# A change to a kernel

A Trainium2 kernel in Tile for eight cores. Each change is traced through the code before it is run; then its result is given, and at the end why.

## The inputs

From the reference program:

~~~python
D_MODEL = 1024
BATCH = 1
SEQ = 1024
DEPTH = 1
PLE_DIM = 256
GDN_HEADS = 4
GDN_HEAD_DIM = 128
GDN_WIDTH = GDN_HEADS * GDN_HEAD_DIM
GDN_CONV = 4
GDN_CHUNK = 64
SB_HEADS = 8
SB_HEAD_DIM = 64
SB_WIDTH = SB_HEADS * SB_HEAD_DIM
SB_BLOCK = 128
D_MIX = GDN_WIDTH + SB_WIDTH
IN_COLS = 4 * GDN_WIDTH + 2 * GDN_HEADS + 3 * SB_WIDTH
N_GROUPS = 8
EXPERTS_PER_GROUP = 8
N_EXPERTS = N_GROUPS * EXPERTS_PER_GROUP
TOP_K = 2
D_EXPERT = D_MODEL // 4
MOE_BLOCK = 128
EPS = 1e-6
kernel_name = 'hybrid_gdn_stickbreak_hmoe_block'
_drawn_inputs = setup_float32
def setup_float32(seed: int = 0) -> dict:
    key = jax.random.key(0)
    ks = jax.random.split(key, 22)
    f32 = jnp.float32
    def normal(k, shape, scale):
        return jax.random.normal(k, shape, f32) * scale
    def gain(k, shape):
        return 1.0 + 0.02 * jax.random.normal(k, shape, f32)
    return {
        'x': normal(ks[0], (BATCH, SEQ, D_MODEL), 1.0),
        'p': normal(ks[1], (DEPTH, BATCH, SEQ, PLE_DIM), 1.0),
        'ln_mix': gain(ks[2], (DEPTH, D_MODEL)),
        'w_in': normal(ks[3], (DEPTH, D_MODEL, IN_COLS), D_MODEL ** -0.5),
        'conv_w': normal(ks[4], (DEPTH, GDN_CONV, 3 * GDN_WIDTH), GDN_CONV ** -0.5),
        'a_log': jnp.log(jax.random.uniform(ks[5], (DEPTH, GDN_HEADS), f32, 1.0, 16.0)),
        'dt_bias': normal(ks[6], (DEPTH, GDN_HEADS), 0.1),
        'gdn_norm_w': gain(ks[7], (DEPTH, GDN_HEAD_DIM)),
        'sb_norm_w': gain(ks[8], (DEPTH, SB_HEAD_DIM)),
        'w_out': normal(ks[9], (DEPTH, D_MIX, D_MODEL), D_MIX ** -0.5),
        'ln_moe': gain(ks[10], (DEPTH, D_MODEL)),
        'w_router_group': normal(ks[11], (DEPTH, D_MODEL, N_GROUPS), D_MODEL ** -0.5),
        'b_router_group': normal(ks[12], (DEPTH, N_GROUPS), 0.01),
        'w_router_expert': normal(ks[13], (DEPTH, D_MODEL, N_EXPERTS), D_MODEL ** -0.5),
        'b_router_expert': normal(ks[14], (DEPTH, N_EXPERTS), 0.01),
        'w_expert_gate': normal(ks[15], (DEPTH, N_EXPERTS, D_MODEL, D_EXPERT), D_MODEL ** -0.5),
        'w_expert_up': normal(ks[16], (DEPTH, N_EXPERTS, D_MODEL, D_EXPERT), D_MODEL ** -0.5),
        'w_expert_down': normal(ks[17], (DEPTH, N_EXPERTS, D_EXPERT, D_MODEL), D_EXPERT ** -0.5),
        'ln_ple': gain(ks[18], (DEPTH, D_MODEL)),
        'w_ple_gate': normal(ks[19], (DEPTH, D_MODEL, D_MODEL), D_MODEL ** -0.5),
        'w_ple_proj': normal(ks[20], (DEPTH, PLE_DIM, D_MODEL), PLE_DIM ** -0.5),
        'ln_final': gain(ks[21], (D_MODEL,)),
    }
def setup_float32(seed=0):
    import zlib
    import numpy as np
    out = dict(_drawn_inputs(seed))
    spreads = {}
    factors = {'a_log': 5.089,
     'dt_bias': 8.0,
     'gdn_norm_w': 5.471,
     'sb_norm_w': 3.176,
     'ln_moe': 3.077,
     'b_router_group': 6.598,
     'b_router_expert': 6.183,
     'ln_ple': 8.0,
     'ln_final': 2.748}
    for name, (base, spread) in spreads.items():
        noise = np.random.default_rng([zlib.crc32(name.encode()), seed]).standard_normal(out[name].shape)
        drawn = base * np.exp(spread * noise) if base else spread * noise
        out[name] = jnp.asarray(drawn.astype(out[name].dtype))
    for name, factor in factors.items():
        out[name] = (out[name] * factor).astype(out[name].dtype)
    return out
def setup_inputs():
    return {k: jnp.asarray(v).astype(jnp.bfloat16) for k, v in setup_float32(0).items()}
~~~

## The kernel

This version passes the check below. Parts that the changes do not touch are left out, as marked.

~~~python
import ml_dtypes
import numpy as np
import concourse.bass as bass
from concourse import mybir
from concourse.libnrt import PhysicalAddress, get_dma_mask_from_physical, logical_to_physical_core_id
F32 = mybir.dt.float32
F32R = mybir.dt.float32r
BF = mybir.dt.bfloat16
FP = mybir.dt.float16
I32 = mybir.dt.int32
U32 = mybir.dt.uint32
A = mybir.ActivationFunctionType
OP = mybir.AluOpType
AX = mybir.AxisListType
GROUPS = [list(range(8))]
P = 128
C = 192
# ... lines 18 to 23 left out
POOL = [mybir.EngineType.Pool]
# ... lines 25 to 31 left out
def _route(arm, rank):
    phys = logical_to_physical_core_id(arm.logical - arm.logical % 8 + rank, arm.node_id_4)
    return PhysicalAddress.from_phys(phys, node_id=arm.node_id_4)
def _engines(mask):
    return bin(mask).count("1")
def _send_all(tc, cc, sem, outs, sends):
    for arm in tc.SwitchCoreId(POOL, n=128):
        me = arm.logical % 8
        for rank, dst, src in sends(me):
            to = _route(arm, rank)
            cc.remote_dma(
                dst,
                src,
                remote_sem=sem,
                pid=to.pnc,
                routing_id=to.rid,
                dma_engine_mask=get_dma_mask_from_physical(arm.pa.phys, to.phys),
            )
        total = 0
        for s in range(8):
            n = sum(1 for rank, _, _ in sends(s) if rank == me)
            total += n * _engines(get_dma_mask_from_physical(_route(arm, s).phys, arm.pa.phys))
        if total:
            cc.wait_inc(sem, total, acquire=outs)
def _send_fused(tc, cc, sem, outs, sends):
# ... lines 57 to 61 left out
    for arm in tc.SwitchCoreId(POOL, n=128):
        me = arm.logical % 8
        pieces = {}
        for rank, dst, src in sends(me):
            to = _route(arm, rank)
            pieces.setdefault(masks(arm, me, rank), []).append(([src], [bass.Dst(dst, rid=to.rid, pnc=to.pnc, write_sem=sem.sem)]))
        cc.remote_dma_fused([bass.RemoteDMATransfer(dma_engine_mask=m, pieces=p) for m, p in pieces.items()])
# ... lines 69 to 72 left out
        if total:
            cc.wait_inc(sem, total, acquire=outs)
def _constants():
# ... lines 76 to 103 left out
    pid = np.zeros((8, P, 2), np.float32)
# ... lines 105 to 107 left out
def kernel(tc, ins, outs):
# ... lines 109 to 112 left out
    mm = nc.tensor.matmul
    act = nc.scalar.activation
    tt = nc.vector.tensor_tensor
    stt = nc.vector.scalar_tensor_tensor
    ts = nc.vector.tensor_scalar
# ... lines 118 to 121 left out
    pid = nc.sync.partition_id()
# ... lines 123 to 128 left out
    def after(later, earlier):
        tc.add_manual_dep(
# ... lines 131 to 133 left out
            reason="table order",
# ... lines 135 to 137 left out
        r.append(act(o, o, A.Exp, scale=-0.5))
# ... lines 139 to 149 left out
    with es:
        cp = es.enter_context(tc.tile_pool(name="consts", bufs=1))
        carry = es.enter_context(tc.tile_pool(name="carry", bufs=1))
        pa = ExitStack()
        early = ExitStack()
        sm = pa.enter_context(tc.tile_pool(name="sm", bufs=1))
        ring = pa.enter_context(tc.tile_pool(name="ring", bufs=2))
        b3 = pa.enter_context(tc.tile_pool(name="b3", bufs=3))
# ... lines 158 to 168 left out
        def one(nm, dt=F32, w=512):
# ... lines 170 to 197 left out
        nc.sync.dma_start(out=cwb[0:64, 0, :], in_=conv[:, bass.ds(pid * 64, 64)].rearrange("t c -> c t"))
        nc.sync.dma_start(out=cwb[64:128, 0, :], in_=conv[:, bass.ds(pid * 64 + 512, 64)].rearrange("t c -> c t"))
        nc.sync.dma_start(out=cwb[0:64, 1, :], in_=conv[:, bass.ds(pid * 64 + 1024, 64)].rearrange("t c -> c t"))
        pidt = carry.tile([P, 2], F32, name="pidt")
        nc.sync.dma_start(out=pidt[:], in_=pidc[bass.ds(pid, 1), :, :].rearrange("o p c -> (o p) c"))
        hv = sm.tile([P, 2], BF, name="hv")
        nc.sync.dma_start(out=hv[:, 0:1], in_=ins["a_log"][0, bass.ds(h, 1)].partition_broadcast(P))
        nc.sync.dma_start(out=hv[:, 1:2], in_=ins["dt_bias"][0, bass.ds(h, 1)].partition_broadcast(P))
# ... lines 206 to 210 left out
        wload(nc.sync, 128, pid * 64 + 1024, 64)
        wload(nc.sync, 192, pid * 64 + 3080, 64)
        wload(nc.sync, 256, pid * 64 + 2056, 64)
        wload(nc.sync, 320, pid * 64 + 2568, 64)
# ... lines 215 to 217 left out
        nc.sync.dma_start(out=nw[:, 0:128], in_=ins["gdn_norm_w"][0, :].partition_broadcast(P))
        nc.sync.dma_start(out=nw[:, 128:192], in_=ins["sb_norm_w"][0, :].partition_broadcast(P))
        xo = carry.tile([P, 1024], BF, name="xo", tag="xo")
        nc.sync.dma_start(out=xo[:], in_=x[bass.ds(pid * 128, P), :])
        cb2 = cp.tile([P, C + 9 * P + 32], BF, name="cb2")
        nc.sync.dma_start(out=cb2[:], in_=bfc[:, 4 * P :])
        wr = carry.tile([P, 8, 72], BF, name="wr", tag="wr")
        nc.sync.dma_start(out=wr[:, :, 0:8], in_=ins["w_router_group"][0, :, :].rearrange("(k p) n -> p k n", p=P))
        nc.sync.dma_start(out=wr[:, :, 8:72], in_=ins["w_router_expert"][0, :, :].rearrange("(k p) n -> p k n", p=P))
        br = carry.tile([P, 72], BF, name="br")
        nc.sync.dma_start(out=br[:, 0:8], in_=ins["b_router_group"][0, :].partition_broadcast(P))
        nc.sync.dma_start(out=br[:, 8:72], in_=ins["b_router_expert"][0, :].partition_broadcast(P))
        lns = carry.tile([P, 3, 8], BF, name="lns")
        for i, nm in enumerate(("ln_moe", "ln_ple")):
            nc.sync.dma_start(out=lns[:, i, :], in_=ins[nm][0, :].rearrange("(k p) -> p k", p=P))
        nc.sync.dma_start(out=lns[:, 2, :], in_=ins["ln_final"][:].rearrange("(k p) -> p k", p=P))
# ... lines 234 to 237 left out
        iotaC = cb2[:, 0:C]
        sel = [cb2[0:16, C + e * P : C + (e + 1) * P] for e in range(9)]
        iota8 = cb2[:, C + 9 * P + 24 : C + 9 * P + 32]
        wgu = [None] * 8
        wdn = [None] * 8
        def load_expert(pool, e):
            if pool is None:
                wf = wo[:].rearrange("p a b -> p (a b)")
# ... lines 246 to 250 left out
            nc.sync.dma_start(out=g[:, :, 0:256], in_=ins["w_expert_gate"][0, e, :, :].rearrange("(k p) n -> p k n", p=P))
            nc.sync.dma_start(out=g[:, :, 256:512], in_=ins["w_expert_up"][0, e, :, :].rearrange("(k p) n -> p k n", p=P))
            nc.sync.dma_start(out=d[:, :, :], in_=ins["w_expert_down"][0, e, :, :].rearrange("(k p) n -> p k n", p=P))
# ... lines 254 to 258 left out
        def wsplit(eng, a, n, cpy):
            W32 = wa.tile([P, 8, n], F32, name=f"W32_{a}", tag=f"W32{a % 256 // 128}")
            eng.tensor_tensor(out=W32[:], in0=WA[:, :, a : a + n], in1=ln64[:].unsqueeze(2).to_broadcast([P, 8, n]), op=OP.mult)
# ... lines 262 to 265 left out
            eng.tensor_tensor(out=Wl[:, :, a : a + n], in0=W32[:], in1=Wh[:, :, a : a + n], op=OP.subtract)
# ... lines 267 to 279 left out
        def row_scales(half):
# ... lines 281 to 285 left out
            tt(out=rhl[:, 1, s], in0=rs[:, s], in1=rhl[:, 0, s], op=OP.subtract)
            rbp = one(f"rbp{half}")
            for b in range(4):
                for i in range(2):
                    mm(rbp[:, b * P : (b + 1) * P], lhsT=rhl[:, i, 4 * half + b : 4 * half + b + 1].to_broadcast([P, P]), rhs=id16, start=i == 0, stop=i == 1)
# ... lines 291 to 294 left out
        for k in range(8):
            act(Wh[:, k, 0:P], WA[:, k, 0:P], A.Copy, scale=ln64[:, k : k + 1])
            stt(out=Wl[:, k, 0:P], in0=WA[:, k, 0:P], scalar=ln64[:, k : k + 1], in1=Wh[:, k, 0:P], op0=OP.mult, op1=OP.subtract)
# ... lines 298 to 313 left out
        def conv_half(j, n, np_):
# ... lines 315 to 317 left out
            for i in range(1, 4):
                stt(out=y[0:np_, o : o + 512], in0=u[0:np_, o + i : o + i + 512], scalar=cwf[0:np_, j, i : i + 1], in1=y[0:np_, o : o + 512], op0=OP.mult, op1=OP.add)
            silus.append(act(y[0:np_, o : o + 512], y[0:np_, o : o + 512], A.Silu))
# ... lines 321 to 335 left out
        cc = pa.enter_context(
            tc.collective(replica_groups=GROUPS, shared_outs=[Qr[:], Kr[:], Vr[:], Sr[:], recvS[:], recvG[:]], sems=5)
        )
        def half_to_pair(dst, src, a):
            def sends(me):
                o = 64 * (me % 2)
                return [(r, dst[o : o + 64, :], src[a : a + 64, 512 * (r % 2) : 512 * (r % 2) + 512]) for r in (me ^ 1, me)]
            return sends
        sq_, sk_ = half_to_pair(Qr, ys[0], 0), half_to_pair(Kr, ys[0], 64)
        _send_all(tc, cc, cc.sems[0], [Qr[:], Kr[:]], lambda me: sk_(me)[:1] + sq_(me)[:1] + sk_(me)[1:] + sq_(me)[1:])
        rsoh = sm.tile([P, 4], F32, name="rsoh")
        tt(out=rsoh[:], in0=rs[:, 4:8], in1=rs[:, 0:4], op=OP.subtract)
        stt(out=rsoh[:], in0=rsoh[:], scalar=pidt[:, 1:2], in1=rs[:, 0:4], op0=OP.mult, op1=OP.add)
        nc.vector.tensor_scalar_mul(out=rsoh[:], in0=rsoh[:], scalar1=1.0 / 64)
        TM = sm.tile([P, 4, 130], F32, name="TM")
        for b in range(4):
            ps = sml(f"tm{b}", F32, 130)
            for k in range(8):
                for W, hl in ((Wh, 0), (Wl, 1)):
                    mm(ps[:], lhsT=xT[:, k, bass.ds(todd * 512 + b * P, P)], rhs=W[:, k, 384:514], start=(k == 0 and hl == 0), stop=(k == 7 and hl == 1))
# ... lines 356 to 359 left out
        def expo(o, i, f=A.Exp, **kw):
            r = act(o, i, f, **kw)
            after(r, tables)
            exps.append(r)
# ... lines 364 to 372 left out
        ts(out=ta[:], in0=TM[:, :, 129], scalar1=dtb[:], scalar2=None, op0=OP.add)
# ... lines 374 to 378 left out
        stt(out=g[:], in0=ta[:], scalar=0.0, in1=tn[:], op0=OP.max, op1=OP.add)
        ts(out=g[:], in0=g[:], scalar1=ea[:], scalar2=-1.0, op0=OP.mult, op1=OP.mult)
# ... lines 381 to 388 left out
        tt(out=glm[:], in0=gc[:, 4:8], in1=gc[:, 0:4], op=OP.subtract)
        expo(glm[:], glm[:])
        bg = sm.tile([P, 4], F32, name="bg")
        tt(out=bg[:], in0=beta[:], in1=egc[:, 0:4], op=OP.mult)
        def bc4(ap):
            return ap.unsqueeze(1).to_broadcast([P, 4, P])
# ... lines 395 to 399 left out
        for j, src in ((1, Kr), (0, Qr)):
            sq = t2(f"sq{j}", "Bq", F32R)
            act(sq[:], src[:], A.Square)
# ... lines 403 to 408 left out
            stt(out=kn[:], in0=src[:], scalar=128.0**-0.5 if j == 0 else 1.0, in1=rn[:], op0=OP.mult, op1=OP.mult)
            nrm.append(kn)
# ... lines 411 to 414 left out
        for b in range(4):
            mm(gbp[:, b * P : (b + 1) * P], lhsT=g[:, b : b + 1].to_broadcast([P, P]), rhs=Ucum, start=True, stop=True)
        DT = t2("DT", "F")
        for b in range(4):
            ts(out=DT[:, b * P : (b + 1) * P], in0=gbp[:, b * P : (b + 1) * P], scalar1=gc[:, b : b + 1], scalar2=0.0, op0=OP.subtract, op1=OP.min)
# ... lines 420 to 422 left out
        tt(out=v4(DT), in0=v4(DT), in1=bc4(smask), op=OP.mult)
        bhl = sm.tile([P, 2, 4], FP, name="bhl")
        nc.vector.tensor_copy(out=bhl[:, 0, :], in_=beta[:])
        tt(out=bhl[:, 1, :], in0=beta[:], in1=bhl[:, 0, :], op=OP.subtract)
        bbp = sml("bbp")
        for b in range(4):
            for i in range(2):
                mm(bbp[:, b * P : (b + 1) * P], lhsT=bhl[:, i, b : b + 1].to_broadcast([P, P]), rhs=id16, start=i == 0, stop=i == 1)
        Bm = t2("Bm", "A")
        tt(out=Bm[:], in0=bbp[:], in1=DT[:], op=OP.mult)
        DTi = t2("DTi", "G")
        nc.gpsimd.tensor_tensor(out=v4(DTi), in0=v4(DT), in1=bc4(id32), op=OP.add)
# ... lines 435 to 439 left out
        tt(out=LT[:], in0=kkp[:], in1=Bm[:], op=OP.mult)
# ... lines 441 to 443 left out
        for nm, tag, lvs in (("LTa", "kbv", (1, 2, 3, 4)), ("LTc", "Wc", (5, 6))):
            t = sm.tile([P, len(lvs), 512], FP, name=nm, tag=tag)
            for i, lv in enumerate(lvs):
                LTb[lv] = t[:, i, :]
        XT = t1("XT0")
        tt(out=v4(XT), in0=v4(LTh), in1=bc4(MT[0]), op=OP.mult)
        tt(out=v4(XT), in0=bc4(id16), in1=v4(XT), op=OP.subtract)
# ... lines 451 to 458 left out
        for lv in range(1, 7):
# ... lines 460 to 475 left out
            tt(out=Xn[:], in0=zp[:], in1=X[:], op=OP.add)
# ... lines 477 to 480 left out
        tt(out=LTl[:], in0=LT[:], in1=LTh[:], op=OP.subtract)
        ix = t2("ix", "A")
        tt(out=v4(ix), in0=bc4(id16), in1=v4(X), op=OP.subtract)
# ... lines 484 to 489 left out
        tt(out=R1[:], in0=ix[:], in1=rp[:], op=OP.subtract)
# ... lines 491 to 495 left out
        tt(out=TT[:], in0=rt[:], in1=XT[:], op=OP.add)
# ... lines 497 to 505 left out
        silus.append(act(sz[:], TM[:, :, 0:128], A.Silu))
# ... lines 507 to 509 left out
        _send_all(tc, cc, cc.sems[1], [Vr[:]], half_to_pair(Vr, ys[1], 0))
# ... lines 511 to 516 left out
        for b in range(4):
            s = slice(b * P, (b + 1) * P)
            act(kbv[:, b * 256 : b * 256 + 128], ktp[:, s], A.Copy, scale=bg[:, b : b + 1])
            ts(out=kd[:, s], in0=ktp[:, s], scalar1=glm[:, b : b + 1], scalar2=None, op0=OP.mult)
# ... lines 521 to 525 left out
        tt(out=qkd[:], in0=kqp[:], in1=DTi[:], op=OP.mult)
# ... lines 527 to 555 left out
        for b in range(4):
            s = slice(b * P, (b + 1) * P)
            stt(out=AT[:, s], in0=id32, scalar=egc[:, 4 + b : 5 + b], in1=ap_[:, s], op0=OP.mult, op1=OP.subtract)
        def step(nm, b, S):
            ps = sml(f"{nm}p{b}", F32, 128)
            s = slice(b * P, (b + 1) * P)
            mm(ps[:], lhsT=AT[:, s], rhs=S, start=True, stop=True)
            Sn = sm.tile([P, P], F32, name=f"{nm}{b}")
            tt(out=Sn[:], in0=ps[:], in1=Bs[:, s], op=OP.add)
            return Sn
        S = Bs[:, 0:P]
        for b in range(1, 4):
            S4 = step("Sz", b, S)
            S = S4[:]
        _send_all(tc, cc, cc.sems[2], [Sr[:]], lambda me: [(me ^ 1, Sr[:], S4[:])])
# ... lines 571 to 574 left out
        tt(out=GT[:], in0=qg[:], in1=gp_[:], op=OP.subtract)
# ... lines 576 to 580 left out
        ts(out=S0[:], in0=Sr[:], scalar1=pidt[:, 1:2], scalar2=None, op0=OP.mult)
        S = S0[:]
        for b in range(4):
            s = slice(b * P, (b + 1) * P)
            mm(ot[:, s], lhsT=GT[:, s], rhs=S, start=False, stop=True, skip_group_check=True)
            if b < 3:
                Sn = step("S", b, S)
                S = Sn[:]
# ... lines 589 to 593 left out
        tt(out=og[:], in0=ot[:], in1=sz[:].rearrange("p b c -> p (b c)"), op=OP.mult)
# ... lines 595 to 598 left out
        ts(out=nwf[:, 0:128], in0=nw[:, 0:128], scalar1=1.0, scalar2=None, op0=OP.mult)
        ts(out=nwf[:, 128:192], in0=nw[:, 128:192], scalar1=1.0, scalar2=None, op0=OP.mult)
        mg = t2("mg", "Bq")
        for b in range(4):
            s = slice(b * P, (b + 1) * P)
            stt(out=mg[:, s], in0=og[:, s], scalar=ro[:, b : b + 1], in1=nwf[:, 0:128], op0=OP.mult, op1=OP.mult)
# ... lines 605 to 610 left out
        tt(out=sendG[:, :, 128:256], in0=v4(gtp), in1=sendG[:, :, 0:128], op=OP.subtract)
# ... lines 612 to 615 left out
        for n in range(2):
# ... lines 617 to 621 left out
            stt(out=Qs[64:128, s], in0=qk[0:64, :], scalar=0.125, in1=Qs[0:64, s], op0=OP.mult, op1=OP.subtract)
            act(Kh[64:128, s], qk[64:128, :], A.Copy)
            act(Kh[0:64, s], qk[64:128, :], A.Copy)
            tt(out=Kl[64:128, s], in0=qk[64:128, :], in1=Kh[64:128, s], op=OP.subtract)
            nc.gpsimd.tensor_copy(out=Kl[0:64, s], in_=Kl[64:128, s])
        dv = sm.tile([P, 1024], F32, name="dv", tag="u0")
        tt(out=dv[64:128, :], in0=us[1][64:128, 2:1026], in1=us[1][64:128, 3:1027], op=OP.subtract)
# ... lines 629 to 636 left out
        early.close()
        pbs = ExitStack()
        pb = pbs.enter_context(tc.tile_pool(name="pb", bufs=1, side="right", reuse_waits="tile"))
        wo = pb.tile([P, 8, 1024], BF, name="wo")
        nc.sync.dma_start(out=wo[:], in_=ins["w_out"][0, :, :].rearrange("(k p) n -> p k n", p=P))
        pb1 = pbs.enter_context(tc.tile_pool(name="pb1", bufs=1, side="right", reuse_waits="tile"))
        for e in range(NPRE):
            load_expert(pb1, e)
        osb = [sm.tile([P, 4, 64], F32, name=f"osb{i}", tag=t) for i, t in enumerate(("TM", "rbc"))]
        sigs = []
        Rs = {}
        def sticks(b):
            L = P * (b + 1)
# ... lines 650 to 658 left out
            sigs.append(act(sg[:, :L], ps[:, :L], A.Sigmoid, scale=-1.0))
            for e in silus + exps:
                after(sigs[-1], e)
            R = b3.tile([P, 1024], F32, name=f"R{b}", tag="R") if b > 3 else sm.tile([P, L], F32, name=f"R{b}", tag=("onr", "LTl", "u1", "y1")[b])
            nc.vector.tensor_tensor_scan(out=R[:, 0:L][:, ::-1], data0=sg[:, 0:L][:, ::-1], data1=sg[:, 0:L][:, ::-1], initial=1.0, op0=OP.mult, op1=OP.min)
            Rs[b] = R
        def values(b):
            L = P * (b + 1)
            R = Rs[b]
            wtp2 = big(f"wtp{b}")
            for j in range(b + 1):
                nc.tensor.transpose(wtp2[:, j * P : (j + 1) * P], R[:, j * P : (j + 1) * P], id32)
# ... lines 671 to 677 left out
            po = (one if b > 2 else sml)(f"po{b}", F32, 64)
# ... lines 679 to 690 left out
        for i in range(2):
            tt(out=ms[:, 4 * i : 4 * i + 4, :], in0=osb[i][:], in1=ro[:, 4 + 4 * i : 8 + 4 * i].unsqueeze(2).to_broadcast([P, 4, 64]), op=OP.mult)
        stp = one("stp")
# ... lines 694 to 696 left out
        tt(out=sendS[:, :, 128:256], in0=v4(stp), in1=sendS[:, :, 0:128], op=OP.subtract)
        def rot(me):
            return [(me + d) % 8 for d in range(8)]
        _send_all(
            tc,
            cc,
            cc.sems[3],
            [recvG[:]],
            lambda me: [(d, recvG[:, me // 2, :], sendG[:, d % 4, :]) for d in rot(me) if d // 4 == me % 2],
        )
        _send_fused(
            tc,
            cc,
            cc.sems[4],
            [recvS[:]],
            lambda me: [
                (d, recvS[64 * (me % 2) : 64 * (me % 2) + 64, me // 2, :], sendS[64 * (d % 2) : 64 * (d % 2) + 64, d // 2, :])
                for d in rot(me)
# ... lines 715 to 718 left out
        for src, off in ((recvG, 0), (recvS, 4)):
            for _ in range(4 if off else 0):
                mm(wm[:], lhsT=id16, rhs=sendS[:, :, 0:128], start=True, stop=True)
            for n in range(2):
                for r in range(4):
                    for hl in range(2):
                        i = mm(
                            xp1[n][:],
                            lhsT=src[:, r, hl * 128 : hl * 128 + 128],
                            rhs=wo[:, off + r, n * 512 : n * 512 + 512],
# ... lines 729 to 732 left out
        pa.close()
        lnf = carry.tile([P, 3, 8], F32, name="lnf")
        nc.vector.tensor_copy(out=lnf[:], in_=lns[:])
        xap = es.enter_context(tc.tile_pool(name="xap", bufs=1, reuse_waits="tile"))
        pb = pbs.enter_context(tc.tile_pool(name="pb2", bufs=1, side="right", reuse_waits="tile"))
        def gated(gate, dst, src):
            nc.gpsimd.tensor_copy(out=dst[0:1, 0, 0:1], in_=gate)
            nc.sync.dma_start(out=dst, in_=src)
        def late_expert(e, gate, g=None, d=None):
            if g is None:
                g = pb.tile([P, 8, 512], BF, name=f"wgu{e}")[:]
                d = pb.tile([P, 2, 1024], BF, name=f"wdn{e}")[:]
            gated(gate, g[:, :, 0:256], ins["w_expert_gate"][0, e, :, :].rearrange("(k p) n -> p k n", p=P))
            gated(gate, g[:, :, 256:512], ins["w_expert_up"][0, e, :, :].rearrange("(k p) n -> p k n", p=P))
            gated(gate, d, ins["w_expert_down"][0, e, :, :].rearrange("(k p) n -> p k n", p=P))
            wgu[e], wdn[e] = g, d
        late_expert(5, recvS[0:1, 0, 0:1])
        payx = xap.tile([P, 1024], BF, name="payx", tag="payx")
        payc = xap.tile([P, 16], BF, name="payc")
        xall = xap.tile([P, 8, 1024], BF, name="xall")
# ... lines 753 to 759 stand in the diff
            wrh = rt_.tile([P, 8, 144], FP, name="wrh")
            wr32 = rt_.tile([P, 8, 72], F32, name="wr32")
            tt(out=wr32[:], in0=wr[:], in1=lnf[:, 0, :].unsqueeze(2).to_broadcast([P, 8, 72]), op=OP.mult)
            nc.vector.tensor_copy(out=wrh[:, :, 0:72], in_=wr32[:])
            tt(out=wrh[:, :, 72:144], in0=wr32[:], in1=wrh[:, :, 0:72], op=OP.subtract)
            x1 = rt_.tile([P, 1024], F32, name="x1")
            xh = rt_.tile([P, 1024], FP, name="xh")
            xl = rt_.tile([P, 1024], FP, name="xl")
            for n in range(2):
                s = slice(512 * n, 512 * n + 512)
                tt(out=x1[:, s], in0=xp1[n][:], in1=xo[:, s], op=OP.add)
# ... lines 771 to 774 left out
                tt(out=xl[:, s], in0=xtp[:], in1=xh[:, s], op=OP.subtract)
                act(payx[:, s], x1[:, s], A.Copy)
            dbg("x1", x1[:])
            n = ag.remote_dma_broadcast_einops(xall[:], payx[:], remote_sem=ag.sems[0], repeat="R p f -> S p R f")
            ag.wait_inc(ag.sems[0], n, acquire=[xall[:]])
# ... lines 780 to 794 left out
            stt(out=lg[:], in0=lp[:], scalar=r2[:], in1=br[:], op0=OP.mult, op1=OP.add)
            dbg("lg", lg[:])
            gm = rt_.tile([P, 8], F32, name="gm")
            gi = rt_.tile([P, 8], U32, name="gi")
# ... lines 799 to 802 left out
            ts(out=oh[:], in0=iota8, scalar1=gif[:], scalar2=None, op0=OP.is_equal)
            em = rt_.tile([P, 8, 8], F32, name="em")
            tt(out=em[:], in0=lg[:, 8:72].rearrange("p (g e) -> p g e", g=8), in1=oh[:].unsqueeze(2).to_broadcast([P, 8, 8]), op=OP.mult)
            el = rt_.tile([P, 8], F32, name="el")
            nc.vector.tensor_reduce(out=el[:], in_=em[:].rearrange("p g e -> p e g"), axis=AX.X, op=OP.add)
            em8 = rt_.tile([P, 8], F32, name="em8")
            ei8 = rt_.tile([P, 8], U32, name="ei8")
            nc.vector.max_with_indices(em8[:], ei8[:], el[:])
            dl = rt_.tile([P, 1], F32, name="dl")
            tt(out=dl[:], in0=em8[:, 1:2], in1=em8[:, 0:1], op=OP.subtract)
            ngm = rt_.tile([P, 1], F32, name="ngm")
            nc.vector.tensor_scalar_mul(out=ngm[:], in0=gm[:, 0:1], scalar1=-1.0)
            ge = rt_.tile([P, 8], F32, name="ge")
            gs = rt_.tile([P, 1], F32, name="gs")
            act(ge[:], lg[:, 0:8], A.Exp, bias=ngm[:], accum_out=gs[:])
            dle = act(dl[:], dl[:], A.Exp)
            eif = rt_.tile([P, 2], F32, name="eif")
            nc.vector.tensor_copy(out=eif[:], in_=ei8[:, 0:2])
            den = rt_.tile([P, 1], F32, name="den")
            stt(out=den[:], in0=dl[:], scalar=1.0, in1=gs[:], op0=OP.add, op1=OP.mult)
            gw = rt_.tile([P, 2], F32, name="gw")
            nc.vector.reciprocal(out=gw[:, 0:1], in_=den[:])
            tt(out=gw[:, 1:2], in0=gw[:, 0:1], in1=dl[:], op=OP.mult)
            o1 = rt_.tile([P, 8], F32, name="o1")
# ... lines 827 to 833 stand in the diff
        n = ag.remote_dma_broadcast_einops(call[:], payc[:], remote_sem=ag.sems[1], repeat="R p f -> S p R f")
        ag.wait_inc(ag.sems[1], n, acquire=[call[:]])
        ag_.close()
        silu_set = preload("silu_and_others", dle)
        gate = payc[0:1, 0:1]
        pt = pb.tile([P, 8, 256], BF, name="pt")
        gated(gate, pt[:], ins["p"][0, 0, :, :].rearrange("(b p) n -> p b n", p=P))
        pw = pb.tile([P, 2, 1024], BF, name="pw")
        gated(gate, pw[:], ins["w_ple_proj"][0, :, :].rearrange("(k p) n -> p k n", p=P))
        late_expert(6, gate)
        wf = wo[:].rearrange("p a b -> p (a b)")
        late_expert(7, gate, wf[:, 0:4096].rearrange("p (a b) -> p a b", a=8), wf[:, 4096:6144].rearrange("p (a b) -> p a b", a=2))
        pg = pb.tile([P, 8, 1024], BF, name="pg")
        gated(gate, pg[:], ins["w_ple_gate"][0, :, :].rearrange("(k p) n -> p k n", p=P))
        mo = pbs.enter_context(tc.tile_pool(name="mo", bufs=1, reuse_waits="tile"))
        mw = pbs.enter_context(tc.tile_pool(name="mw", bufs=2, reuse_waits="tile"))
        mp = pbs.enter_context(tc.tile_pool(name="mp", bufs=1, space=bass.MemoryType.PSUM, reuse_waits="tile"))
        mq = pbs.enter_context(tc.tile_pool(name="mq", bufs=2, space=bass.MemoryType.PSUM, reuse_waits="tile"))
# ... lines 852 to 855 left out
        m = mo.tile([P, 8], BF, name="m")
        mf = mo.tile([P, 8], F32, name="mf")
        mx = mo.tile([P, 8], BF, name="mx")
        pm = mo.tile([P, 8], F32, name="pm")
        ts(out=mf[:], in0=call[:, :, 9], scalar1=pidt[:, 0:1], scalar2=None, op0=OP.is_equal)
        nc.vector.tensor_copy(out=m[:], in_=mf[:])
        mi = mo.tile([P, 8], F32, name="mi")
        nc.vector.tensor_tensor_scan(out=mi[:], data0=mf[:], data1=mf[:], initial=0.0, op0=OP.add, op1=OP.max)
        tt(out=mx[:], in0=mi[:], in1=mf[:], op=OP.subtract)
        pos = acc(0, "pos", [P, 8])
        mm(pos[:], lhsT=sub, rhs=m[:], start=True, stop=False)
# ... lines 867 to 876 stand in the diff
            x8 = mo.tile([P, 8, 8], BF, name="x8")
            i8 = mo.tile([P, 8, 8], F32, name="i8")
            for g_ in range(8):
                ts(out=m8[:, g_, :], in0=call[:, :, 9], scalar1=float(g_), scalar2=None, op0=OP.is_equal)
                nc.vector.tensor_tensor_scan(out=i8[:, g_, :], data0=m8[:, g_, :], data1=m8[:, g_, :], initial=0.0, op0=OP.add, op1=OP.max)
            nc.vector.tensor_copy(out=m8b[:], in_=m8[:])
            tt(out=x8[:], in0=i8[:], in1=m8[:], op=OP.subtract)
            m8f = m8b[:].rearrange("p g b -> p (g b)")
            p8 = two("u", "p8", [P, 3, 64])
            mm(p8[:, 0, :], lhsT=sub, rhs=m8f, start=True, stop=False)
            mm(p8[:, 0, :], lhsT=oneb, rhs=x8[:].rearrange("p g b -> p (g b)"), start=False, stop=True)
# ... lines 888 to 894 stand in the diff
                    in0=m8b[:, :, b].unsqueeze(2).to_broadcast([P, 8, 8]),
                    in1=wp[:, b, :].unsqueeze(1).to_broadcast([P, 8, 8]),
                    op=OP.mult,
                )
            for b in range(8):
                mm(p8[:, 2, :], lhsT=oneb, rhs=ge[:, b, :, :].rearrange("p g e -> p (g e)"), start=b == 0, stop=b == 7)
            cs = mo.tile([P, 8], F32, name="cs")
            nc.vector.tensor_reduce(out=cs[:], in_=p8[:, 1, :].rearrange("p (g b) -> p g b", g=8), axis=AX.X, op=OP.add)
            mxc = mo.tile([P, 2], F32, name="mxc")
            nc.vector.tensor_reduce(out=mxc[:, 0:1], in_=cs[:], axis=AX.X, op=OP.max)
            nc.vector.tensor_reduce(out=mxc[:, 1:2], in_=p8[:, 2, :], axis=AX.X, op=OP.max)
            stt(out=mxi[:], in0=mxc[:, 1:2], scalar=float(C - CE), in1=mxc[:, 0:1], op0=OP.add, op1=OP.max)
            tt(out=i8[:], in0=m8[:], in1=p8[:, 0, :].rearrange("p (g b) -> p g b", g=8), op=OP.mult)
            sl = mo.tile([P, 8], F32, name="sl")
            nc.vector.tensor_reduce(out=sl[:], in_=i8[:].rearrange("p g b -> p b g"), axis=AX.X, op=OP.add)
# ... lines 910 to 919 stand in the diff
        r4 = mo.tile([P, 2], F32, name="r4")
# ... lines 921 to 926 stand in the diff
            nc.gpsimd.memset(Pm[:, :, C:], 0.0)
            nc.gpsimd.memset(xb[:, :, C:], 0.0)
            for b in range(8):
                eng = nc.vector
                eng.tensor_scalar(out=Pm[:, b, 0:C], in0=iotaC, scalar1=pm[:, b : b + 1], scalar2=mf[:, b : b + 1], op0=OP.is_equal, op1=OP.mult)
            more = then(Pm)
            for d0 in range(0, 8, 2):
# ... lines 934 to 940 stand in the diff
                    nc.vector.tensor_copy(out=xb[:, d0 : d0 + 2, 0:C], in_=xp[:])
            return Pm, xb, more
        def ple_pick(u, Pm):
# ... lines 944 to 950 stand in the diff
            for d0 in range(0, 8, 2):
                lp = acc((0, 3, 2, 0)[d0 // 2], f"pl{d0}{u}", [P, 2, C])
                for i in range(2):
                    d = d0 + i
                    for k in range(2):
                        mm(lp[:, i, :], lhsT=pw[:, k, d * P : (d + 1) * P], rhs=pc[:, k, :], start=k == 0, stop=k == 1)
                act(lph[:, d0 : d0 + 2, :], lp[:], A.Copy, scale=0.5)
            return lph
        def dense_experts(u, Pm, xb):
            gb = tile_("gb", u, [P, 9, C], BF, "hE")
            hc = tile_("hc", u, [P, 8, C], BF)
            gp = acc(0, f"gp{u}", [16, C])
            for b in range(8):
                mm(gp[:], lhsT=call[:, b, :], rhs=Pm[:, b, 0:C], start=b == 0, stop=b == 7)
# ... lines 965 to 971 left out
            for k in range(8):
                stt(out=hc[:, k, :], in0=xb[:, k, 0:C], scalar=lnf[:, 0, k : k + 1], in1=gb[:, 8, :], op0=OP.mult, op1=OP.mult)
            ple_pick(u, Pm)
            lph = ple_side(u)
            yb = [acc(i, f"y{i}{u}", [P, 2, C]) for i in range(4)]
            for e in range(8):
                gps = two("g", f"g{e}{u}")
                ups = two("u", f"u{e}{u}")
                for dst, off in ((gps, 0), (ups, 256)):
                    for i in range(2):
                        for k in range(8):
                            mm(dst[:, i, :], lhsT=wgu[e][:, k, off + i * P : off + (i + 1) * P], rhs=hc[:, k, :], start=k == 0, stop=k == 7)
                sg = mw.tile([P, 2, C], BF, name=f"sg{e}{u}", tag="sg")
                last = act(sg[:], gps[:], A.Silu)
                tt(out=sg[:], in0=sg[:], in1=gb[:, e, :].unsqueeze(1).to_broadcast([P, 2, C]), op=OP.mult)
                hd = mw.tile([P, 2, C], BF, name=f"hd{e}{u}", tag="hd")
                tt(out=hd[:], in0=ups[:], in1=sg[:], op=OP.mult)
                for d in range(8):
                    for k in range(2):
                        mm(yb[d // 2][:, d % 2, :], lhsT=wdn[e][:, k, d * P : (d + 1) * P], rhs=hd[:, k, :], start=e == 0 and k == 0 and d % 2 == 0, stop=e == 7 and k == 1, skip_group_check=True)
            return yb, last, lph
        def lists(Pm):
            gsp = acc(1, "gsp", [P, 2, 16])
            for j in range(2):
                for b in range(8):
# ... lines 997 to 1002 stand in the diff
            mm(ep[:, 0, :], lhsT=sub, rhs=mk[:, 0, :], start=True, stop=True)
            mm(ep[:, 1, :], lhsT=sub, rhs=mk[:, 1, :], start=True, stop=False)
            mm(ep[:, 1, :], lhsT=oneb, rhs=mk[:, 0, :], start=False, stop=True)
            em_ = mo.tile([P, 2, 8], BF, name="em2")
            stt(out=em_[:], in0=ep[:], scalar=1.0, in1=mk[:], op0=OP.add, op1=OP.mult)
            P2 = carry.tile([P, 2, 8, CE], BF, name="P2", tag="sendS")
            P2g = carry.tile([P, 2, 8, CE], BF, name="P2g", tag="sendG")
            for j in range(2):
                tt(
                    out=P2[:, j, :, :],
                    in0=iotaC[:, 1 : CE + 1].unsqueeze(1).to_broadcast([P, 8, CE]),
                    in1=em_[:, j, :].unsqueeze(2).to_broadcast([P, 8, CE]),
                    op=OP.is_equal,
                )
            for j in range(2):
                nc.gpsimd.tensor_tensor(out=P2g[:, j, :, :], in0=P2[:, j, :, :], in1=gs[:, j, 0:8].unsqueeze(2).to_broadcast([P, 8, CE]), op=OP.mult)
            return gs, P2, P2g
        def experts(u, Pm, xb, gs, P2, P2g):
            hct = [carry.tile([P, 1024], BF, name=f"hct{j}", tag=("recvS", "recvG")[j]) for j in range(2)]
            for j, (a, n) in enumerate(HALF):
# ... lines 1023 to 1025 left out
                if j:
                    act(hct[j][:], hp_[:], A.Copy, scale=gs[:, j, 8:9])
                else:
                    ts(out=hct[j][:], in0=hp_[:], scalar1=gs[:, j, 8:9], scalar2=None, op0=OP.mult)
            ple_pick(u, Pm)
            hE = tile_("hE", u, [P, 8, 8 * CE], BF)
            for k in range(8):
# ... lines 1033 to 1037 left out
                else:
                    hev = ts(out=hE[:, k, :], in0=ps[:], scalar1=lnf[:, 0, k : k + 1], scalar2=None, op0=OP.mult)
# ... lines 1040 to 1042 left out
            for j, (a, n) in enumerate(HALF):
# ... lines 1044 to 1049 left out
            for p_ in range(4):
# ... lines 1051 to 1073 left out
                if p_ == 1:
                    for k in range(8):
                        after(ts(out=pg[:, k, :], in0=pg[:, k, :], scalar1=lnf[:, 1, k : k + 1], scalar2=None, op0=OP.mult), hd_)
            return yb, last, lph
        mhalf = mo.tile([P, 1], F32, name="mhalf")
        nc.vector.memset(mhalf[:], -0.5)
        def ple(u, xb, yb, silu, lph):
# ... lines 1081 to 1083 left out
            xf = tile_("xf", u, [P, 8, 2 * P], BF, "Pm")
# ... lines 1085 to 1087 left out
            outc = tile_("outc", u, [P, 2, 1024], BF, "yE")
            pr = [slice(2 * i, 2 * i + 2) for i in range(4)]
            for i in range(4):
                tt(out=hp[:, pr[i], :], in0=yb[i][:], in1=xb[:, pr[i], 0:C], op=OP.add)
                act(sqn[:, pr[i], 0:C], hp[:, pr[i], :], A.Square)
            for i in range(4):
                nc.gpsimd.tensor_tensor(out=x2[:, pr[i], :], in0=hp[:, pr[i], :], in1=lph[:, pr[i], :], op=OP.add)
# ... lines 1095 to 1101 left out
            for d0 in range(0, 8, 2):
                s = slice(d0, d0 + 2)
                gp = two("ug"[d0 // 2 % 2], f"pg{d0}{u}")
                for i in range(2):
                    for k in range(8):
                        mm(gp[:, i, :], lhsT=pg[:, k, (d0 + i) * P : (d0 + i + 1) * P], rhs=hp[:, k, :], start=k == 0, stop=k == 7)
                z = mw.tile([P, 2, C], BF, name=f"pz{d0}{u}", tag="psz")
                tt(out=z[:], in0=gp[:], in1=r3[:].unsqueeze(1).to_broadcast([P, 2, C]), op=OP.mult)
                sg = mw.tile([P, 2, C], BF, name=f"psg{d0}{u}", tag="psg")
                tanhs.append(act(sg[:], z[:], A.Tanh, scale=0.5))
                after(tanhs[-1], tanh_set)
                t = mw.tile([P, 2, C], BF, name=f"pt{d0}{u}", tag="ptm")
                tt(out=t[:], in0=sg[:], in1=lph[:, s, :], op=OP.mult)
                tt(out=x2[:, s, :], in0=t[:], in1=x2[:, s, :], op=OP.add)
                act(sqn[:, s, 0:C], x2[:, s, :], A.Square)
                act(xf[:, d0, 0:C], x2[:, d0, :], A.Copy, scale=lnf[:, 2, d0 : d0 + 1])
                ts(out=xf[:, d0 + 1, 0:C], in0=x2[:, d0 + 1, :], scalar1=lnf[:, 2, d0 + 1 : d0 + 2], scalar2=None, op0=OP.mult)
                for j in range(2):
                    for i in range(2):
                        nc.tensor.transpose(otp[j][:, (d0 + i) * P : (d0 + i + 1) * P], xf[:, d0 + i, j * P : (j + 1) * P], idb)
            so = acc(1, f"so{u}", [P, 2])
            for j in range(2):
                for k in range(8):
                    mm(so[:, j : j + 1], lhsT=sqn[:, k, j * P : (j + 1) * P], rhs=oneb[:, 0:1], start=k == 0, stop=k == 7)
            ts(out=r4[:], in0=so[:], scalar1=1.0 / 1024, scalar2=1e-6, op0=OP.mult, op1=OP.add)
            nc.gpsimd.tensor_tensor(out=r4[:], in0=r4[:], in1=mhalf[:].to_broadcast([P, 2]), op=OP.pow)
            for j, (a, n) in enumerate(HALF):
                if j:
                    act(outc[0:n, j, :], otp[j][0:n, :], A.Copy, scale=r4[0:n, j : j + 1])
                else:
# ... lines 1132 to 1147 stand in the diff
                at = mo.tile([P, n, 1024], BF, name=f"ot{t}{u}", tag=t)
                ots += [at[:, i, :] for i in range(n)]
            for b in range(8):
                nc.gpsimd.indirect_dma_start(
                    out=ots[b],
                    out_offset=None,
                    in_=buf[:, :],
# ... lines 1155 to 1163 stand in the diff
                outc = ple("s", xb, yb, last, lph)
                for j, (a, n) in enumerate(HALF):
                    nc.sync.dma_start(out=rows[bass.ds(it * C + a, n), :], in_=outc[0:n, j, :])
                nc.vector.tensor_scalar_add(out=pm[:], in0=pm[:], scalar1=-float(C))
            over = buf[8 * C : 8 * C + 8 * R2, :].rearrange("(r n) d -> r n d", r=8)
            with tc.collective(replica_groups=GROUPS, shared_outs=[over], sems=1) as cc:
                n = cc.remote_dma_broadcast_einops(over, rows[:, :], remote_sem=cc.sems[0], repeat="R n d -> S R n d")
                cc.wait_inc(cc.sems[0], n, acquire=[over])
            gather("s", idx)
        pbs.close()
~~~

## The check

Each version is built for the chip and then run in the instruction-level simulator with its race detector on. The run must end, and the outputs must be finite and agree with the reference within bounds. A version can fail by a data race, a semaphore race, a deadlock, NaN or inf, wrong values, a read of memory that it has not written, or a refusal by the build. The simulator fills memory that was never written with NaN and refuses most reads of bytes that still belong to an earlier tile. Tile gives a tile its slot at its first write; tiles of one tag take their slots in the order in which the code first writes them, while other ready work may be reordered; a deadlock over slots is found when the kernel is built. The race detector takes semaphore waits and drains, with what follows from them, as order. Queue order serves between TensorE's matmuls and transposes, except in the row-tile case below; on another engine it does not order a compute instruction's write after an earlier compute instruction's read, whatever the distance. It also counts as data races, when nothing orders them, two engines on one PSUM bank and 32-partition quadrant, reads included; two matmuls from different row tiles of one tiling mode into one bank and quadrant; and two Pool instructions in which different Q7 cores both read or both write the same 16 partitions, the cores being counted from each operand's start partition. A wait on an engine's compute instruction covers its earlier compute instructions. Most reads of SBUF or PSUM bytes last written under another tensor's name are refused, padding included.

## Change 1, to the kernel above

~~~diff
--- before.py
+++ after.py
@@ -753,7 +753,6 @@
         call = xap.tile([P, 8, 16], BF, name="call")
         buf = nc.dram_tensor("rowbuf", [8 * C + 8 * R2, 1024], BF)
         rows = nc.dram_tensor("myrows", [R2, 1024], BF)
-        nc.sync.dma_start(out=buf[0:1, :], in_=x[0:1, :])
         ag_ = ExitStack()
         ag = ag_.enter_context(tc.collective(replica_groups=GROUPS, shared_outs=[xall[:], call[:]], sems=2))
         with tc.tile_pool(name="rt", bufs=1, reuse_waits="tile") as rt_, tc.tile_pool(name="rtp", bufs=1, space=bass.MemoryType.PSUM, reuse_waits="tile") as rp_:
@@ -827,7 +826,10 @@
             o2 = rt_.tile([P, 8], F32, name="o2")
             ts(out=o1[:], in0=iota8, scalar1=eif[:, 0:1], scalar2=gw[:, 0:1], op0=OP.is_equal, op1=OP.mult)
             ts(out=o2[:], in0=iota8, scalar1=eif[:, 1:2], scalar2=gw[:, 1:2], op0=OP.is_equal, op1=OP.mult)
-            nc.vector.memset(payc[:, 10:16], 0.0)
+            nc.vector.tensor_copy(out=payc[:, 10:11], in_=cb2[:, C + 9 * P : C + 9 * P + 1])
+            nc.vector.tensor_copy(out=payc[:, 11:12], in_=pidt[:, 0:1])
+            nc.vector.memset(payc[:, 12:13], 1.0)
+            nc.vector.memset(payc[:, 13:16], 0.0)
             nc.vector.tensor_copy(out=payc[:, 8:9], in_=r2[:])
             nc.vector.tensor_copy(out=payc[:, 9:10], in_=gif[:])
             tt(out=payc[:, 0:8], in0=o1[:], in1=o2[:], op=OP.add)
@@ -867,10 +869,16 @@
         mm(pos[:], lhsT=oneb, rhs=mx[:], start=False, stop=True)
         nc.vector.tensor_copy(out=pm[:], in_=pos[:])
         idx = mo.tile([P, 8], I32, name="idx")
-        idx0 = mo.tile([P, 8], I32, name="idx0")
         mxi = mo.tile([P, 1], I32, name="mxi")
-        is0 = mo.tile([P, 1], F32, name="is0")
-        ts(out=is0[:], in0=pidt[:, 0:1], scalar1=0.0, scalar2=None, op0=OP.is_equal)
+        away = mo.tile([P, 1], F32, name="away")
+        notme = mo.tile([P, 1], F32, name="notme")
+        tk = mo.tile([P, 2], F32, name="tk")
+        im = mo.tile([P, 2], I32, name="im")
+        imo = mo.tile([P, 1], I32, name="imo")
+        iall = mo.tile([P, 12], I32, name="iall")
+        nc.vector.tensor_scalar_add(out=away[:], in0=cb2[:, C + 9 * P : C + 9 * P + 1], scalar1=2048.0)
+        ts(out=notme[:], in0=pidt[:, 0:1], scalar1=0.0, scalar2=None, op0=OP.is_gt)
+        nc.vector.tensor_copy(out=iall[:], in_=away[:].to_broadcast([P, 12]))
         def rows_of_tokens():
             m8 = mo.tile([P, 8, 8], F32, name="m8")
             m8b = mo.tile([P, 8, 8], BF, name="m8b")
@@ -888,7 +896,7 @@
             mm(p8[:, 1, :], lhsT=oneb, rhs=m8f, start=True, stop=True)
             wp = mo.tile([P, 8, 8], BF, name="wp")
             ts(out=wp[:], in0=call[:, :, 0:8], scalar1=0.0, scalar2=None, op0=OP.is_gt)
-            ge = xap.tile([P, 8, 8, 8], BF, name="ge8", tag="payx")
+            ge = mo.tile([P, 8, 8, 8], BF, name="ge8")
             for b in range(8):
                 tt(
                     out=ge[:, b, :, :],
@@ -910,10 +918,6 @@
             rw = mo.tile([P, 8], F32, name="rw")
             stt(out=rw[:], in0=call[:, :, 9], scalar=float(R2), in1=sl[:], op0=OP.mult, op1=OP.add)
             nc.vector.tensor_scalar_add(out=idx[:], in0=rw[:], scalar1=float(8 * C))
-            ok = mo.tile([P, 8], F32, name="ok")
-            ts(out=ok[:], in0=sl[:], scalar1=float(C), scalar2=is0[:], op0=OP.is_lt, op1=OP.mult)
-            stt(out=rw[:], in0=call[:, :, 9], scalar=float(C), in1=sl[:], op0=OP.mult, op1=OP.add)
-            tt(out=idx0[:], in0=rw[:], in1=ok[:], op=OP.mult)
         gT = mo.tile([16, C], BF, name="gT")
         pc = carry.tile([P, 2, C], BF, name="pc", tag="wr")
         r3 = mo.tile([P, C], F32, name="r3")
@@ -921,6 +925,7 @@
         HALF = ((0, 128), (128, C - 128))
         def tile_(nm, u, shape, dt, tag=None):
             return mo.tile(shape, dt, name=nm + u, tag=tag or nm)
+        held = {"x": xall, "p": pt}
         def select(u, then=lambda Pm: None):
             Pm = tile_("Pm", u, [P, 8, 2 * P], BF)
             xb = tile_("xb", u, [P, 8, 2 * P], BF)
@@ -934,7 +939,7 @@
                 xp = two("gu"[d0 // 2 % 2], f"xp{d0}{u}")
                 for i in range(2):
                     for b in range(8):
-                        mm(xp[:, i, :], lhsT=xall[:, b, (d0 + i) * P : (d0 + i + 1) * P], rhs=Pm[:, b, 0:C], start=b == 0, stop=b == 7)
+                        mm(xp[:, i, :], lhsT=held["x"][:, b, (d0 + i) * P : (d0 + i + 1) * P], rhs=Pm[:, b, 0:C], start=b == 0, stop=b == 7)
                 if d0 % 4 == 0:
                     act(xb[:, d0 : d0 + 2, 0:C], xp[:], A.Copy)
                 else:
@@ -944,7 +949,7 @@
             xp = acc(2, f"pxp{u}", [P, 2, C])
             for i in range(2):
                 for b in range(8):
-                    mm(xp[:, i, :], lhsT=pt[:, b, i * P : (i + 1) * P], rhs=Pm[:, b, 0:C], start=b == 0, stop=b == 7)
+                    mm(xp[:, i, :], lhsT=held["p"][:, b, i * P : (i + 1) * P], rhs=Pm[:, b, 0:C], start=b == 0, stop=b == 7)
             act(pc[:], xp[:], A.Copy)
         def ple_side(u):
             lph = tile_("lph", u, [P, 8, C], BF)
@@ -997,6 +1002,11 @@
                     mm(gsp[:, j, :], lhsT=Pm[:, b, j * P : (j + 1) * P], rhs=call[:, b, :], start=b == 0, stop=b == 7)
             gs = mo.tile([P, 2, 16], F32, name="gs2")
             nc.vector.tensor_copy(out=gs[:], in_=gsp[:])
+            for j in range(2):
+                ts(out=tk[:, j : j + 1], in0=gs[:, j, 11:12], scalar1=float(P), scalar2=gs[:, j, 10:11], op0=OP.mult, op1=OP.add)
+                tt(out=tk[:, j : j + 1], in0=tk[:, j : j + 1], in1=away[:], op=OP.subtract)
+                stt(out=im[:, j : j + 1], in0=tk[:, j : j + 1], scalar=gs[:, j, 12:13], in1=away[:], op0=OP.mult, op1=OP.add)
+            stt(out=imo[:], in0=notme[:], scalar=8192.0, in1=im[:, 0:1], op0=OP.mult, op1=OP.add)
             mk = mo.tile([P, 2, 8], BF, name="mk")
             ts(out=mk[:], in0=gs[:, :, 0:8], scalar1=0.0, scalar2=None, op0=OP.is_gt)
             ep = acc(2, "ep", [P, 2, 8])
@@ -1132,16 +1142,62 @@
                     ts(out=outc[0:n, j, :], in0=otp[j][0:n, :], scalar1=r4[0:n, j : j + 1], scalar2=None, op0=OP.mult)
             return outc
         Pm, xb, more = select("", lists)
+        rec = xap.tile([P, 8, 1024], BF, name="rec", tag="xall")
+        rec2 = [wo[:, 6:8, :], pb.tile([P, 2, 1024], BF, name="rec2", tag="pt")[:]]
+        xr = x.rearrange("(b p) d -> p b d", p=P)
+        nc.sync.dma_start(out=rec[:], in_=xr)
+        for i in range(2):
+            nc.sync.dma_start(out=rec2[i], in_=xr[:, 0:2, :])
+        landing = [iall[:], rec[:, 0:4, :], rec[:, 4:8, :], rec2[0], rec2[1]]
+        out_ = ExitStack()
+        cc = out_.enter_context(tc.collective(replica_groups=GROUPS, shared_outs=landing, sems=5, alternate_barrier_sems=True))
+        def to_first(rows, waits):
+            for arm in tc.SwitchCoreId(POOL, n=128):
+                me = arm.logical % 8
+                to = _route(arm, 0)
+                for sem, dst, src in rows(me, 64 * (me % 2)):
+                    cc.remote_dma(dst, src, remote_sem=sem, pid=to.pnc, routing_id=to.rid, dma_engine_mask=get_dma_mask_from_physical(arm.pa.phys, to.phys))
+                if me == 0:
+                    each = [_engines(get_dma_mask_from_physical(_route(arm, r).phys, arm.pa.phys)) for r in range(8)]
+                    for sem, n, outs_ in waits:
+                        cc.wait_inc(sem, sum(n * e for n, e in zip(n, each)), acquire=outs_)
+        to_first(
+            lambda me, o: [
+                (cc.sems[0], iall[:, me : me + 1], im[:, 0:1]),
+                (cc.sems[0], iall[o : o + 64, 8 + me // 2 : 9 + me // 2], im[0:64, 1:2]),
+            ],
+            [(cc.sems[0], [2] * 8, landing[:1])],
+        )
         yb, last, lph = experts("", Pm, xb, *more)
         outc = ple("", xb, yb, last, lph)
-        with tc.collective(replica_groups=GROUPS, shared_outs=[buf[:, :]], sems=1, alternate_barrier_sems=True) as cc:
-            _send_all(
-                tc,
-                cc,
-                cc.sems[0],
-                [buf[:, :]],
-                lambda me: [(0, buf[me * C + a : me * C + a + n, :], outc[0:n, j, :]) for j, (a, n) in enumerate(HALF)],
+        to_first(
+            lambda me, o: [(cc.sems[1 + me // 4], rec[:, me, :], outc[:, 0, :])] * (me > 0) + [(cc.sems[3 + me // 4], rec2[me // 4][o : o + 64, me // 2 % 2, :], outc[0:64, 1, :])],
+            [
+                (cc.sems[1], [0, 1, 1, 1, 0, 0, 0, 0], landing[1:2]),
+                (cc.sems[3], [1, 1, 1, 1, 0, 0, 0, 0], landing[3:4]),
+                (cc.sems[2], [0, 0, 0, 0, 1, 1, 1, 1], landing[2:3]),
+                (cc.sems[4], [0, 0, 0, 0, 1, 1, 1, 1], landing[4:5]),
+            ],
+        )
+        out_.close()
+        stores = []
+        def scatter(src, ix):
+            st = nc.gpsimd.indirect_dma_start(
+                out=out[:, :],
+                out_offset=bass.IndirectOffsetOnAxis(ap=ix.bitcast(U32), axis=0),
+                in_=src,
+                in_offset=None,
+                oob_is_err=False,
             )
+            for e in stores:
+                tc.declare_no_dep(st.ins, e.ins, reason="each output row is the row of one slot")
+            stores.append(st)
+        scatter(outc[:, 0, :], imo[:])
+        for die in range(2):
+            for r in range(4 * die + (die == 0), 4 * die + 4):
+                scatter(rec[:, r, :], iall[:, r : r + 1])
+            for r in range(2):
+                scatter(rec2[die][:, r, :], iall[:, 8 + 2 * die + r : 9 + 2 * die + r])
         def gather(u, ix):
             ots = []
             for t, n, _ in (("x2", 1, BF), ("hE", 4, BF), ("xb", 1, BF), ("hc", 1, BF), ("lph", 1, BF)):
@@ -1155,9 +1211,15 @@
                     in_offset=bass.IndirectOffsetOnAxis(ap=ix[:, b : b + 1].bitcast(U32), axis=0),
                 )
                 nc.sync.dma_start(out=out[b * P : (b + 1) * P, :], in_=ots[b])
-        gather("", idx0)
         mcnt = nc.values_load(mxi[0:1, 0:1], min_val=0, max_val=1024 + C)
         with tc.If(mcnt > C):
+            xagain = xap.tile([P, 8, 1024], BF, name="xagain", tag="xall")
+            pagain = pb.tile([P, 8, 256], BF, name="pagain", tag="pt")
+            held = {"x": xagain, "p": pagain}
+            nc.sync.dma_start(out=pagain[:], in_=ins["p"][0, 0, :, :].rearrange("(b p) n -> p b n", p=P))
+            with tc.collective(replica_groups=GROUPS, shared_outs=[xagain[:]], sems=1) as cc:
+                n = cc.remote_dma_broadcast_einops(xagain[:], payx[:], remote_sem=cc.sems[0], repeat="R p f -> S p R f")
+                cc.wait_inc(cc.sems[0], n, acquire=[xagain[:]])
             with tc.For_i(0, NSLOW) as it:
                 Pm, xb, _ = select("s")
                 yb, last, lph = dense_experts("s", Pm, xb)
~~~

### Trace

1. Hunks in order.
- The seeding DMA of `buf[0:1, :]` is removed.
- `payc` columns 10 to 12 gain row, rank and 1.0.
- `idx0` and `is0` go. `away`, `notme`, `tk`, `im`, `imo` and `iall` [P,12] come.
- `ge8` moves from tag `payx` to pool `mo`.
- The `ok`/`idx0` computation is removed.
- `held` names the sources that `select` and `ple_pick` read.
- `lists` computes `im` and `imo`.
- `rec` takes tag `xall`; `rec2` takes `wo[:, 6:8, :]` and tag `pt`. A five-semaphore collective, `to_first` and the scatters replace the old collective.
- `gather("", idx0)` is removed.
- The slow branch refills `xagain` and `pagain`.

2. Is the token number right? `xo` comes from `x[bass.ds(pid * 128, P), :]`, so rank r, row p is token 128r+p. The mask `call[:, :, 9]` equal to `pidt[:, 0:1]` compares groups with the rank, so column 11 carries the rank. Column 10 is `cb2[:, C + 9 * P]`, whose contents lie in `_constants`, left out; it has to be the partition number. Values up to 127 and 7 are exact in bf16, and a one-hot `Pm` gives exact fp32 sums.

3. What of empty slots? `Pm[:, :, C:]` is memset to 0 and unused slots below C match no token, so `gs[:, j, 12:13]` is 0 and `im` = `away` (2048+p). For a filled slot, (128r+p' − away)·1 + away is the token exactly. With scalar `gs` F32 beside an immediate and outputs int32, the operands are ordinary VectorE forms in SBUF.

4. Do the new `payc` columns disturb the gates? `dense_experts` multiplies 16 rows of `call`, and `sel` picks nine of them. The gate columns 0 to 7 and `r2` at 8 are unchanged. All 16 columns are written before the broadcast: 0:8, 8, 9, 10, 11, 12, 13:16.

5. Index transfer. Rank 0 sends to `iall[:, 0:1]` and `iall[0:64, 8:9]`. Rank 3 sends to column 3 and `iall[64:128, 9:10]`. Rank 7 sends to column 7 and `iall[64:128, 11:12]`. No two destinations overlap. Rank 0 waits for two transfers from each of eight ranks, times each sender's engine count, the same formula as `_send_all`; this is the full total, so an early partial count from one rank cannot pass it. In `sum(n * e for n, e in zip(n, each))` the outer `zip` is evaluated with the list `n`, so the shadowing is harmless.

6. Row transfer. Ranks 1 to 3 put 128 rows in `rec[:, me]` on semaphore 1, ranks 4 to 7 on semaphore 2. Halves: ranks 0 and 1 fill `rec2[0][:, 0]`, ranks 2 and 3 `rec2[0][:, 1]`; ranks 4 to 7 fill `rec2[1]` on semaphore 4. Waits are [0,1,1,1], [1,1,1,1], and twice the upper four. Each matches its sends: rank 0 skips `rec` by `(me > 0)` and stores `outc[:, 0, :]` through `imo`. Scatter columns 8+2·die+r equal 8+me//2. Counts agree.

7. Could a remote write land on bytes still in use? `rec` needs the slot of `xall`, whose last readers are the `select("")` matmuls; the local DMA writes `rec` first, and the collective that lists it in `landing` opens afterwards. `wo[:, 6:8, :]` is elements 6144 to 8191 per partition; expert 7 uses 0:6144. The `w_out` matmuls read that part earlier, and Tile tracks the write after read.

8. `rec2[1]` is the sharper case. It is written in the code before `experts`, yet `ple_pick` inside `experts` reads `held["p"]`, which is `pt`. Does this form a cycle? A release depends on all accessors, so the DMA into `rec2` waits for the `pxp` matmuls. Those need `Pm`, `pt` and PSUM accumulator 2, last used by `ep` in `lists`. Nothing printed before them in `experts` reads `rec2`, `iall` or a result of the collective. Pool work they need, such as the memset of `Pm`, precedes the collective. On SP, the gated loads of `pt`, `pw` and `pg` come earlier. The DMA, the collective opening and `to_first` simply slide behind `ple_pick`, and other ready work may run first. No cycle appears in the printed lines; lines 1023-1025 are left out.

9. Space: `rec2[1]` is 2·1024·2 = 4096 bytes, equal to `pt` at 8·256·2. `rec` and `xagain` equal `xall`. `ge8` adds 1024 bytes to `mo`, with small tiles beside it; the total cannot be formed.

10. Scatters. Each slot is one token, so in-range rows are distinct across slots and ranks, as the Trainium skill's DMA page asks within one DMA. Across DMAs, `declare_no_dep` removes order between writes that touch different rows. Unfilled slots hold 2048 or more against 1024 rows, and `oob_is_err=False` is given; no `bounds_check` is passed, and how the builder bounds the index is not printed. On ranks above 0 `imo` adds 8192 and `iall` remains `away`, so nothing is stored there. The removed gather stored filler row 0 there, which could not match a reference, so rank 0's output is evidently the one compared.

11. Are all rows stored on rank 0? With `mcnt` at most C every group fits in 192 slots. Otherwise the slow branch's `gather("s", idx)` writes every row from `buf` rows past 8C, so losing `buf` row 0 is harmless. Its writes to `out` follow the scatters by tracked dependency.

12. Slow branch sources: `held` is reassigned in `kernel`'s scope, so the closures see `xagain` and `pagain`. `payx` keeps its slot until the slow branch's broadcast has read it, and `ge8`, which no longer takes its tag, need not wait for that. `xagain` follows `rec` in its slot, after the scatters read it.

13. Barrier semaphores: the collective after `ag` keeps `alternate_barrier_sems=True`. The two in the branch use the default set with the `For_i` between them, as the first collective and `ag` do with work between. The printed lines show no wait that a foreign increment meets.

14. Weighing. No certain fault was found. The riskiest new access is the DMA into `rec2[1]` ahead of the last read of `pt`; the release of `pt` after `ple_pick` closes it. Residual doubts are the constant column and the out-of-range indices. The forecast is that the version will pass.

Verdict before the run: it passes the check (chance of passing: 66 in 100).

### Result

The version passed the check.

## Why change 1 passed

A near version read memory that it had not written, or went out of bounds:

~~~text
concourse.bass_interp.WorkerFailure: Worker process crashed during simulation: 6 (exit code 1), 7 (exit code 1)
Worker 6 raised RuntimeError: Attempt to read data for sbuf tensor rec_4569 (id: 287) accessed memory that's potentially conflicting with
- xall_3524 (line 752, id: 188)
(The other workers' errors are in this exception's `raised`, and on stderr.)
~~~

From that version to this one:

~~~diff
--- before.py
+++ after.py
@@ -1143,30 +1143,45 @@
             return outc
         Pm, xb, more = select("", lists)
-        yb, last, lph = experts("", Pm, xb, *more)
-        outc = ple("", xb, yb, last, lph)
         rec = xap.tile([P, 8, 1024], BF, name="rec", tag="xall")
         rec2 = [wo[:, 6:8, :], pb.tile([P, 2, 1024], BF, name="rec2", tag="pt")[:]]
-        landing = [iall[:], rec[:], rec2[0], rec2[1]]
-        with tc.collective(replica_groups=GROUPS, shared_outs=landing, sems=3, alternate_barrier_sems=True) as cc:
+        xr = x.rearrange("(b p) d -> p b d", p=P)
+        nc.sync.dma_start(out=rec[:], in_=xr)
+        for i in range(2):
+            nc.sync.dma_start(out=rec2[i], in_=xr[:, 0:2, :])
+        landing = [iall[:], rec[:, 0:4, :], rec[:, 4:8, :], rec2[0], rec2[1]]
+        out_ = ExitStack()
+        cc = out_.enter_context(tc.collective(replica_groups=GROUPS, shared_outs=landing, sems=5, alternate_barrier_sems=True))
+        def to_first(rows, waits):
             for arm in tc.SwitchCoreId(POOL, n=128):
                 me = arm.logical % 8
                 to = _route(arm, 0)
-                o = 64 * (me % 2)
-                for sem, dst, src in (
-                    (cc.sems[0], iall[:, me : me + 1], im[:, 0:1]),
-                    (cc.sems[0], iall[o : o + 64, 8 + me // 2 : 9 + me // 2], im[0:64, 1:2]),
-                    (cc.sems[1], rec[:, me, :], outc[:, 0, :]),
-                    (cc.sems[2], rec2[me // 4][o : o + 64, me // 2 % 2, :], outc[0:64, 1, :]),
-                ):
-                    if me == 0 and sem is cc.sems[1]:
-                        continue
+                for sem, dst, src in rows(me, 64 * (me % 2)):
                     cc.remote_dma(dst, src, remote_sem=sem, pid=to.pnc, routing_id=to.rid, dma_engine_mask=get_dma_mask_from_physical(arm.pa.phys, to.phys))
                 if me == 0:
                     each = [_engines(get_dma_mask_from_physical(_route(arm, r).phys, arm.pa.phys)) for r in range(8)]
-                    cc.wait_inc(cc.sems[0], 2 * sum(each), acquire=landing[:1])
-                    cc.wait_inc(cc.sems[1], sum(each[1:]), acquire=landing[1:2])
-                    cc.wait_inc(cc.sems[2], sum(each), acquire=landing[2:])
+                    for sem, n, outs_ in waits:
+                        cc.wait_inc(sem, sum(n * e for n, e in zip(n, each)), acquire=outs_)
+        to_first(
+            lambda me, o: [
+                (cc.sems[0], iall[:, me : me + 1], im[:, 0:1]),
+                (cc.sems[0], iall[o : o + 64, 8 + me // 2 : 9 + me // 2], im[0:64, 1:2]),
+            ],
+            [(cc.sems[0], [2] * 8, landing[:1])],
+        )
+        yb, last, lph = experts("", Pm, xb, *more)
+        outc = ple("", xb, yb, last, lph)
+        to_first(
+            lambda me, o: [(cc.sems[1 + me // 4], rec[:, me, :], outc[:, 0, :])] * (me > 0) + [(cc.sems[3 + me // 4], rec2[me // 4][o : o + 64, me // 2 % 2, :], outc[0:64, 1, :])],
+            [
+                (cc.sems[1], [0, 1, 1, 1, 0, 0, 0, 0], landing[1:2]),
+                (cc.sems[3], [1, 1, 1, 1, 0, 0, 0, 0], landing[3:4]),
+                (cc.sems[2], [0, 0, 0, 0, 1, 1, 1, 1], landing[2:3]),
+                (cc.sems[4], [0, 0, 0, 0, 1, 1, 1, 1], landing[4:5]),
+            ],
+        )
+        out_.close()
+        stores = []
         def scatter(src, ix):
-            nc.gpsimd.indirect_dma_start(
+            st = nc.gpsimd.indirect_dma_start(
                 out=out[:, :],
                 out_offset=bass.IndirectOffsetOnAxis(ap=ix.bitcast(U32), axis=0),
@@ -1175,9 +1190,13 @@
                 oob_is_err=False,
             )
+            for e in stores:
+                tc.declare_no_dep(st.ins, e.ins, reason="each output row is the row of one slot")
+            stores.append(st)
         scatter(outc[:, 0, :], imo[:])
-        for r in range(1, 8):
-            scatter(rec[:, r, :], iall[:, r : r + 1])
-        for r in range(4):
-            scatter(rec2[r // 2][:, r % 2, :], iall[:, 8 + r : 9 + r])
+        for die in range(2):
+            for r in range(4 * die + (die == 0), 4 * die + 4):
+                scatter(rec[:, r, :], iall[:, r : r + 1])
+            for r in range(2):
+                scatter(rec2[die][:, r, :], iall[:, 8 + 2 * die + r : 9 + 2 * die + r])
         def gather(u, ix):
             ots = []
~~~

The riskiest place is `rec` under tag `xall`: it reuses the bytes of `xall`, and on ranks 1 to 7 no peer ever sends rows into it. Yet every rank runs `scatter(rec[:, r, :], ...)`, since the scatters stand outside the `SwitchCoreId` arms. An index beyond the output drops the store, but the source is still read.

The line that keeps this right is `nc.sync.dma_start(out=rec[:], in_=xr)`, with its companion for `rec2[1]`, which takes the slot of `pt`. Each core writes all of its own `rec` and `rec2[1]` under their own names before the collective opens, so each later read finds bytes that belong to the tile it names. `rec2[0]` is a slice of `wo`, which the `w_out` load had already written.

The near version lacked these loads: `rec` was named in `landing`, in an `acquire=` and as a destination on rank 0, so ranks 1 to 7 never wrote their own. Workers 6 and 7 crashed, and worker 6's message says a read of `rec` touched memory potentially conflicting with `xall`. The message does not name the reading instruction, but in the near version's printed lines only the scatters read `rec`. The deciding rule, refusal of bytes that still belong to an earlier tile, comes from the check and the message.

`iall` needs the same and gets it from `nc.vector.tensor_copy(out=iall[:], ...)`. On rank 0, `acquire=` makes the scatters of `rec` and `rec2` wait for the full counts.

On a chip. No chip run of this version is shown, and a pass in the simulator leaves that open.

The trace in hindsight. Steps 7, 8 and 10 came closest. Step 7 states that "the local DMA writes `rec` first", and step 10 that nothing is stored on ranks above 0; but neither joins them: those ranks still read `rec` and `rec2`, so the preload is what makes that legal for `rec` and `rec2[1]`. Step 14 named the order of the `rec2[1]` load against `pt`, a neighbouring risk, instead.

The counts in steps 5 and 6 recompute correctly: two index transfers per rank, [0,1,1,1] and [1,1,1,1], and twice the upper four. The 4096 bytes in step 9 hold.

Steps 2 and 10 rested on left-out constants and on unseen index bounds; the pass settles both for the simulator. The near version differs in other moves too, such as the earlier index transfer and the split semaphores, and these were not run separately.

To carry over. When a landing tile that reuses another tile's slot is filled by peers on only one core, check that every other core which reads it, even for stores that are dropped, has written the bytes it reads under the tile's own name first.
